# A change to a kernel

A Trainium2 kernel in raw Bass. Each change is traced through the code before it is run; then its result is given, and at the end why.

## The inputs

From the reference program:

~~~python
D_MODEL = 1024
BATCH = 1
SEQ = 1024
DEPTH = 1
MEM_LEN = 256
RW_HEADS = 8
RW_HEAD_DIM = 64
RW_WIDTH = RW_HEADS * RW_HEAD_DIM
DECAY_LORA = 64
AAA_LORA = 64
GATE_LORA = 128
RW_COLS = 3 * RW_WIDTH + DECAY_LORA + AAA_LORA + GATE_LORA
GN_EPS = 64e-5
ML_HEADS = 4
ML_HEAD_DIM = 128
ML_WIDTH = ML_HEADS * ML_HEAD_DIM
ML_CONV = 4
ML_CHUNK = 64
ML_COLS = 4 * ML_WIDTH + 2 * ML_HEADS
ML_NORM_EPS = 1e-6
IN_COLS = RW_COLS + ML_COLS + 2 * D_MODEL
D_FF = 2816
FFN_HALF = 0.5
XA_HEADS = 4
XA_HEAD_DIM = D_MODEL // XA_HEADS
NORM_EPS = 1e-5
kernel_name = "hybrid_rwkv7_mlstm_macaron_memxattn"
~~~

The reference program's inputs, by name, type and shape:

~~~text
x: float32 [1, 1024, 1024]
mem: float32 [1, 256, 1024]
ffn1_norm: float32 [1, 1024]
ffn1_w_gate: float32 [1, 1024, 2816]
ffn1_w_up: float32 [1, 1024, 2816]
ffn1_w_down: float32 [1, 2816, 1024]
mix_norm: float32 [1, 1024]
w_in: float32 [1, 1024, 5896]
rw_mu: float32 [1, 1792]
rw_w0: float32 [1, 512]
rw_w2: float32 [1, 64, 512]
rw_a0: float32 [1, 512]
rw_a2: float32 [1, 64, 512]
rw_g2: float32 [1, 128, 512]
rw_k_k: float32 [1, 512]
rw_k_a: float32 [1, 512]
rw_r_k: float32 [1, 8, 64]
rw_gn_w: float32 [1, 512]
rw_gn_b: float32 [1, 512]
ml_conv_w: float32 [1, 4, 1024]
ml_conv_b: float32 [1, 1024]
ml_i_b: float32 [1, 4]
ml_f_b: float32 [1, 4]
ml_norm: float32 [1, 512]
w_up_rw: float32 [1, 512, 1024]
w_up_ml: float32 [1, 512, 1024]
w_out: float32 [1, 1024, 1024]
xa_norm: float32 [1, 1024]
mem_norm: float32 [1, 1024]
xa_wq: float32 [1, 1024, 1024]
xa_wkv: float32 [1, 1024, 2048]
xa_wo: float32 [1, 1024, 1024]
ffn2_norm: float32 [1, 1024]
ffn2_w_gate: float32 [1, 1024, 2816]
ffn2_w_up: float32 [1, 1024, 2816]
ffn2_w_down: float32 [1, 2816, 1024]
final_norm: float32 [1024]
~~~

## The kernel

This version passes the check below. Parts that the changes do not touch are left out, as marked.

~~~python
from contextlib import ExitStack, nullcontext
import numpy as np
import concourse.bass as bass
from concourse import mybir
P = 128
D = 1024
T = 1024
KD = D // P
HALF = 512
NHALF = T // HALF
MEM = 256
FF = 2816
FFC = FF // P
PAIRS = FFC // 2
BLOCKS = 2 * (PAIRS - 1)
TAIL = 4
DOWN = ((0, 1, 2, 3, 4, 5, 20, 21, 6, 7, 8, 9, 10, 11, 12, 13, 14, 15, 16, 17, 18, 19),
        (20, 21, 13, 14, 15, 16, 17, 18, 7, 8, 9, 10, 11, 12, 19, 6, 0, 1, 2, 3, 4, 5))
KIND = (0, 1, 3, 4, 2, 5, 6)
PLACE = tuple(KIND.index(n) for n in range(7))
WD_SLOTS, WD_RAWS = (3, 0, 1, 2), 3
SEG = 128
NSEG = T // SEG
# ... lines 24 to 26 left out
MH = 4
XH = 4
RW_UNITS = 14
ML_UNITS = 16
GATES = 2 * KD
FILLS = GATES * NHALF
# ... lines 33 to 43 left out
XA_SCALE = (D // XH) ** -0.5
# ... lines 45 to 49 left out
AX_X = mybir.AxisListType.X
C_ID, C_ONES, C_HONES, C_LOW, C_UP, C_UPEQ, C_LEV = (n * P for n in range(7))
# ... lines 52 to 54 left out
C_RSC = C_SEL + MH * P
NCONST = C_RSC + 1
# ... lines 57 to 68 left out
        self.sem, self.per = sem, per
    def at(self, f, n):
        return self.sem, f * self.per + n
# ... lines 72 to 75 left out
def lo_no(q, n):
    return 4 + 7 * q + n + 1
# ... lines 78 to 89 left out
        self.sem, self.names, self.n = sem, names, len(names)
# ... lines 91 to 93 left out
    def sig(self, name):
        assert self.names[self.next % self.n] == name, (name, self.names[self.next % self.n])
        self.next += 1
        return self.sem, 1
    def at(self, name, it):
        return self.sem, (it + 1) * self.n + self.where[name]
# ... lines 100 to 111 left out
B_DVE = ["dS", "S", "yc", "ve", "g1", "g2", "g3", "y1"]
# ... lines 113 to 115 left out
M_DVE = ["arg", "P", "qe", "dmax", "rec0", "rec", "hm", "yc", "ve", "g1", "g2", "g3", "y1", "C", "N"]
M_POOL = ["kw", "dec", "ysq", "y2", "y3"]
Z_PE = ([f"u0{n}" for n in range(RC)] + ["u10", "sum0", "u11", "na0", "nr0", "u12", "u13", "sum1", "na1", "nr1"])
Z_ACT = ([f"s0{n}" for n in range(RC)] + ["g0", "g1", "ln0", "r0", "s10", "nr0", "s11", "s12", "s13", "ln1", "r1", "nr1"])
Z_DVE = (["r00", "x00", "r01", "x01", "a00", "r02", "x02", "a01", "r03", "x03", "a02", "a03",
# ... lines 121 to 127 stand in the diff
    ctx = ExitStack()
    sems = {}
    def sem(name):
# ... lines 131 to 136 left out
    zrw_d = dram("zrw_d", [RW_UNITS, P, T])
# ... lines 138 to 140 left out
    h_d = dram("h_d", [NHALF, P, HROWS * HALF])
# ... lines 142 to 147 left out
    def place(group, after, name, shape, dt=F32):
        at = top.get(group, top[after] if after else base)
# ... lines 150 to 152 left out
        return nc.alloc_sbuf_tensor_at(name, shape, dt, offset=at)
    cst = place("small", None, "cst", [P, NCONST])
# ... lines 155 to 158 left out
    mx = nc.alloc_sbuf_tensor_at("mx", [P, 4 * XH], F32, offset=top["small"] - 128)
# ... lines 160 to 166 left out
    ahi = place("ffn", "x", "ahi", [P, KD, T], F32R)
    alo = place("ffn", "x", "alo", [P, KD, T], F32R)
    edge = end // 64 * 64
# ... lines 170 to 175 left out
        at = top[first] + byte
        assert at + int(np.prod(shape[1:])) * 4 <= edge
        return nc.alloc_sbuf_tensor_at(name, shape, dt, offset=at)
    ROW = 4 * T
# ... lines 180 to 182 left out
    nt_b = nc.alloc_sbuf_tensor_at("nt_b", [P, T], F32, offset=dead)
# ... lines 184 to 187 left out
    wd_raw = [s2_t, s1_t, s4_t]
# ... lines 189 to 191 left out
        nc.alloc_sbuf_tensor_at(n, [P, RC, HALF], F32R, offset=tok_at + k * 2 * ROW)
# ... lines 193 to 237 left out
    ifr, brow, grow = (nc.alloc_sbuf_tensor_at(n, [MH, T], F32, offset=top["x"] + (k + 2) * ROW + 64)
# ... lines 239 to 248 left out
    graw = nc.alloc_sbuf_tensor_at("graw", [P, 2, KD * P], F32, offset=graw_at)
    assert top["fill"] <= edge, top["fill"] - edge
    yhi = place("merge", "common", "yhi", [P, KD, T], F32R)
    ylo = place("merge", "common", "ylo", [P, KD, T], F32R)
    top["merge"] += 2 * ROW
    ysg = nc.alloc_sbuf_tensor_at("ysg", [P, KD, T], F32, offset=top["common"] - KD * ROW)
    sg = place("merge", "common", "sg", [P, 2, 2, T])
    mo = place("merge", "common", "mo", [P, 2, T])
    h_at = top["common"] - 2 * KD * ROW
    def in_h(byte, name, shape, dt=F32):
        assert byte + int(np.prod(shape[1:])) * 4 <= 2 * KD * ROW
        return nc.alloc_sbuf_tensor_at(name, shape, dt, offset=h_at + byte)
    KB = 1024
    qT = in_h(0, "qT", [P, KD, T])
    kTx = in_h(32 * KB, "kTx", [P, KD, MEM])
# ... lines 264 to 272 stand in the diff
    memx = nc.alloc_sbuf_tensor_at("memx", [P, KD, MEM], F32, offset=edge - 8192)
    memq = nc.alloc_sbuf_tensor_at("memq", [P, 2, MEM], F32, offset=dead)
    memh = nc.alloc_sbuf_tensor_at("memh", [P, 2, MEM], F32, offset=dead + 2 * KB)
    memr = nc.alloc_sbuf_tensor_at("memr", [P, 3, MEM], F32, offset=dead + 4 * KB)
    G = [nc.alloc_psum_tensor(f"G{n}", [P, NHALF, HALF], F32) for n in range(4)]
    root_banks = ((G[2][:, 0, :], G[1][:, 0, :]), (G[1][:, 1, :], G[0][:, 1, :]))
    def flat(ap):
        return ap.rearrange("p a b -> p (a b)")
    def blocks(ap, n, odd):
        return ap.rearrange("p (q two b) -> p q two b", two=2, b=1 << n)[:, :, odd, :]
    def con(col, n=P, rows=P):
        return cst[0:rows, col:col + n]
# ... lines 285 to 314 left out
    unit_used = sem("unit_used")
# ... lines 316 to 320 left out
    f_prod = Count2(sem("f_prod"), 2 + 7 * BLOCKS + 2 * (FFC - 1))
    f_lo = Count2(sem("f_lo"), 4 + 7 * BLOCKS + 2 * FFC)
# ... lines 323 to 339 left out
    f_wd = [Count2(sem(f"f_wd{n}"), (2 * FFC - n + WD_RAWS - 1) // WD_RAWS * 16) for n in range(WD_RAWS)]
# ... lines 341 to 358 left out
    rows_made = sem("rows_made")
    gtoks_pe, gtoks_made = sem("gtoks_pe"), sem("gtoks_made")
# ... lines 361 to 382 left out
    xp_pe, xp_act, xp_dve = (Steps(sem(n), x) for n, x in (("xp_pe", XP_PE), ("xp_act", XP_ACT), ("xp_dve", XP_DVE)))
    xo_pe, xo_act, xo_dve = (Steps(sem(n), x) for n, x in (("xo_pe", XO_PE), ("xo_act", XO_ACT), ("xo_dve", XO_DVE)))
# ... lines 385 to 402 left out
        for names, n, tiles, first in stream:
# ... lines 404 to 409 left out
    class Count:
# ... lines 411 to 413 left out
        def advance(self, unit=0, act=0, dve=0, a=0, z=0, norm=0, norms=0):
            self.unit += unit
            self.act += act
            self.dve += dve
            self.a += a
            self.z += z
            self.norm += norm
            self.norms += norms
    def barrier(eng, c):
        arrive(eng, c)
        meet(eng, c)
    def arrive(eng, c):
        c.phase += 1
        eng.drain().then_inc(phase_end, 1)
    def meet(eng, c):
        eng.wait_ge(phase_end, 3 * c.phase)
# ... lines 430 to 433 left out
    def pipelined(eng, iteration, ahead=None):
        if ahead:
            ahead(0)
            iteration(0, True, False)
            with eng.Fori(1, NSEG - 1) as i:
                iteration(i, True, True)
            iteration(NSEG - 1, True, True, more=False)
        else:
            iteration(0, True, False)
            with eng.Fori(1, NSEG) as i:
                iteration(i, True, True)
        iteration(NSEG, False, True)
    def bank_act(n):
        return G[n % 2]
    def bank_dve(n):
        return G[2 + n % 2]
    @block.sync
    def _(sp):
# ... lines 452 to 476 left out
        def segment_io(i):
            more = i < NSEG - 1
# ... lines 479 to 491 left out
        def mixers_io():
# ... lines 493 to 500 left out
            for r in range(2):
                sp.wait_ge(z_out[r], (RW_UNITS // 2 + 2 * MH + 1) * 16)
# ... lines 503 to 514 left out
        def ffn(f, after):
            wg, wu, wd = (a[f"{n}{f + 1}"] for n in ("wg", "wu", "wd"))
            x_from = x_park if f else a["x"]
            def load_pair(q):
                p = (q + 2) // 2
                for r in range(2):
                    if q % 2 == 0:
                        sp.dma_start(raw[:, r, :], wg[2 * p + r]).then_inc(f_raw[0].sem, 16)
                    else:
                        sp.dma_start(xT[:, 2 * r:2 * r + 2, HALF:T],
                                     wu[2 * p + r].rearrange("p (s c) -> p s c", s=2)).then_inc(f_raw[1].sem, 16)
            def store_pair(p):
                sp.wait_ge(*f_alo.at(f, 2 * p + 2))
# ... lines 528 to 537 stand in the diff
                at = place_of(h, t)
                src, s = a_d[t // 2][:, t % 2], f_load[at // 2].sem
                if at < 6:
# ... lines 541 to 549 left out
            sp.wait_ge(*f_lo.at(f, 4))
# ... lines 551 to 553 left out
            for q in range(2, BLOCKS):
                sp.wait_ge(*f_lo.at(f, lo_no(q - 2, 5)))
# ... lines 556 to 559 left out
            last = BLOCKS - 1
            load_down(0)
            sp.wait_ge(*f_store.at(f, (PAIRS - 1) * 16))
            for n, t in ((1, 0), (3, 2), (4, 4)):
                sp.wait_ge(*f_prod.at(f, product_no(last, PLACE[n])))
                load_tile(0, t)
                load_tile(0, t + 1)
                if t < 4:
                    load_down(t // 2 + 1)
# ... lines 569 to 586 stand in the diff
                    load_tile(0, t + 13)
                if h == 1 and t == 21:
                    sp.wait_ge(*f_prod.at(f, down_no(1, j)))
# ... lines 590 to 600 left out
        for names, n, tiles, first, u0 in runs():
# ... lines 602 to 616 left out
            if names == ["wkv"]:
                for u in range(2):
                    load((u0 + u) % 2, "wkv", u, u0 + u)
                sp.wait_ge(unit_used, u0 + credit)
# ... lines 621 to 659 left out
    def _(pool):
# ... lines 661 to 665 left out
        tt = nc.gpsimd.tensor_tensor
        def copies(col):
            return con(col).unsqueeze(1).to_broadcast([P, NH, P])
        def ahead(i):
            pool.wait_ge(zs_in, i * 16 + 16)
            tt(kk[:], zs[:, 4:8, :], vbc("rw_k_k", SEG), ALU.mult).then_inc(*l_pool.sig("kkr"))
            pool.wait_ge(*l_pool.at("kkr", i))
            tt(ksq[:], kk[:], kk[:], ALU.mult).then_inc(*l_pool.sig("sq"))
        def iteration(i, front, back, more=True):
            F, B, M = f_pool, b_pool, m_pool
# ... lines 676 to 730 left out
        def ffn(f, after):
# ... lines 732 to 735 left out
            for r in range(2):
                hi = v_hi[:, 2 * r:2 * r + 2, :].rearrange("p s c -> p (s c)")
                lo = v_lo[:, 2 * r:2 * r + 2, :].rearrange("p s c -> p (s c)")
# ... lines 739 to 768 left out
        for names, n, tiles, first, u0 in runs():
# ... lines 770 to 807 left out
    def _(pe):
# ... lines 809 to 812 left out
        def tile3(dst, k, t, hi, lo, start, stop):
            wh, wl = whi[:, k, t * P:(t + 1) * P], wlo[:, k, t * P:(t + 1) * P]
            nc.tensor.matmul(dst, wh, hi, start=start, stop=False)
            nc.tensor.matmul(dst, wh, lo, start=False, stop=False)
            return nc.tensor.matmul(dst, wl, hi, start=False, stop=stop)
        def product(bank, k, tiles, hi, lo, chunk_ready=None):
# ... lines 819 to 830 left out
        def unit_ready(u):
            pe.wait_ge(split_made, u + (credit + 1))
        def act_bank(n):
            pe.wait_ge(act_free, n + (credit - 1))
        def dve_bank(n):
            pe.wait_ge(dve_free, n + (credit - 1))
# ... lines 837 to 844 left out
        def gemm(n, by, tiles=8, hi=hhi, lo=hlo, chunk_ready=None, after_first=None):
            count = c.act if by == "act" else c.dve
            def body(i, first):
                for r in range(min(n, 2)):
                    (act_bank if by == "act" else dve_bank)(i * 2 + (count + r))
                    unit_ready(i * 2 + (c.unit + r))
                    bank = (bank_act if by == "act" else bank_dve)(count + r)
                    product(bank, (c.unit + r) % 2, range(tiles), hi, lo,
                            chunk_ready if first and r == 0 else None).then_inc(unit_used, 1)
                    if first and r == 0 and after_first:
                        after_first()
            pairs(n, chunk_ready, body)
            c.advance(unit=n, act=n if by == "act" else 0, dve=n if by == "dve" else 0)
        def norm(acc, width):
            c.sq += 4
            c.norms += 1
            pe.wait_ge(*nsq_dve.at("add1", c.sq - 1))
            pe.wait_ge(consts_in, CONSTS * 16)
            dve_bank(c.dve)
            cols = min(width, HALF)
            for h in range(width // cols):
                last = nc.tensor.matmul(bank_dve(c.dve)[:, h, 0:cols], con(C_ONES), acc[:, h * cols:(h + 1) * cols],
                                        start=True, stop=True)
            last.then_inc(norm_sum, 1)
            c.dve += 1
        def norm_chunk(t):
# ... lines 871 to 899 left out
        def ffn(f, nt):
# ... lines 901 to 914 left out
            for r in range(2):
# ... lines 916 to 918 left out
                bank = G[nb] if r else G[5 - nb]
# ... lines 920 to 928 left out
            for q in range(BLOCKS):
                A, B = (G[0], G[1]) if q % 2 == 0 else (G[2], G[3])
# ... lines 931 to 934 left out
                for n, kind in enumerate(KIND):
# ... lines 936 to 946 left out
                    for t in range(RC):
                        hi, lo = ((hhi[:, t, left], hlo[:, t, left]), (t2_hi[:, t, :], t2_lo[:, t, :]),
# ... lines 949 to 955 left out
            def inner(h, j, n, hf):
                b, t = h * FFC + j, DOWN[h][j]
                k, w, cols, at = WD_SLOTS[b % 4], slice(n * P, (n + 1) * P), slice(hf * HALF, (hf + 1) * HALF), place_of(h, t)
                if at is None:
                    hi, lo = act_new[:, t % 2, 0, cols], act_new[:, t % 2, 1, cols]
                elif at < 6:
                    hi, lo = atile[:, at, 0, cols], atile[:, at, 1, cols]
                else:
                    hi, lo = hhi[:, at - 6, cols], hlo[:, at - 6, cols]
# ... lines 965 to 1003 left out
        def ahead(i):
            pe.wait_ge(*f_dve.at("Q", i - 1))
            pe.wait_ge(*l_act.at("ad", i))
            for r in range(RC):
                nc.tensor.matmul(G[1][:, 0, r * P:(r + 1) * P], loraw[0:HD, 0, r * P:(r + 1) * P], lora[0:HD, :],
                                 start=True, stop=True)
                last = nc.tensor.matmul(G[1][:, 1, r * P:(r + 1) * P], loraw[HD:P, 0, r * P:(r + 1) * P],
                                        lora[HD:P, :], start=True, stop=True)
            last.then_inc(*l_pe.sig("lora"))
        made = [0]
        def fill(n):
            for _ in range(n):
                f, at = divmod(made[0], 3 * KD)
                t, way = divmod(at, 3)
                k = f % 2
                if at == 0:
                    if f == 0:
                        for q in range(MH):
                            pe.wait_ge(hq_part[q], 16)
                    if f == GATES:
                        pe.wait_ge(hq_in, 16)
                    pe.wait_ge(gw_in[k], (f // 2 + 1) * 16)
                    pe.wait_ge(ev_made, f + 1)
                last = nc.tensor.matmul(G[3][:, 1, :], gw[:, k, way == 2, t * P:(t + 1) * P],
                                        hq[:, t + (way == 1) * KD, :], start=at == 0, stop=at == 3 * KD - 1)
                if at == 3 * KD - 1:
                    last.then_inc(fill_made, 1)
                made[0] += 1
        unit = 3 * KD
# ... lines 1033 to 1039 left out
        assert sum(sum(x.values()) for x in slots) + 2 * unit == FILLS * unit
        def iteration(i, front, back, more=True):
            F, B, M = f_pe, b_pe, m_pe
            j = i - 1
            g0, g1, g2, m0, m1 = G[0], G[1], G[2], G[3][:, 0, :], G[3][:, 1, :]
# ... lines 1045 to 1226 left out
        def merge():
            def output_chunk(t):
                pe.wait_ge(y_lo, t + 1)
            def half(i, r, n, first):
# ... lines 1231 to 1236 left out
                bank = bank_dve(c.dve + n) if r == 0 else bank_act(c.act + n)
# ... lines 1238 to 1240 left out
                if n == 1:
                    last.then_inc(unit_used, 1)
# ... lines 1243 to 1246 left out
            c.advance(unit=KD, act=KD, dve=KD)
        def keys_values():
            with pe.Fori(0, KD // 2) as i:
                for r in range(2):
                    act_bank(i * 2 + (c.act + r))
                    unit_ready(i * 2 + (c.unit + r))
                    for t in range(KD):
                        last = tile3(bank_act(c.act + r)[:, 0, 0:MEM], (c.unit + r) % 2, t, memhi[:, t, :],
# ... lines 1255 to 1260 stand in the diff
                    for h in range(2):
                        unit_ready(i * 4 + (c.unit + 2 * r + h))
                        k = (c.unit + h) % 2
                        for m in range(2):
                            rows, dst = slice(m * P, (m + 1) * P), bank_act(c.act + r)[:, m, 0:2 * P]
                            for n in range(KD // 2):
                                t, cols = h * (KD // 2) + n, slice(n * 2 * P, (n + 1) * 2 * P)
                                nc.tensor.matmul(dst, memhi[:, t, rows], whi[:, k, cols], start=t == 0, stop=False)
                                nc.tensor.matmul(dst, memhi[:, t, rows], wlo[:, k, cols], start=False, stop=False)
                                last = nc.tensor.matmul(dst, memlo[:, t, rows], whi[:, k, cols], start=False,
# ... lines 1271 to 1326 stand in the diff
        gemm(4, "act", hi=ahi, lo=alo, chunk_ready=norm_chunk, after_first=lambda: norm(nt_b[:], T))
        c.norm += 4
        norm(memr[:, 2, :], MEM)
# ... lines 1330 to 1339 stand in the diff
        c = Count()
        act.sem_inc(act_free, credit)
# ... lines 1342 to 1346 left out
        def park_tokens():
            act.wait_ge(*nh_dve.at("l1", c.norm - 1))
            for q in range(NHALF):
                for n, src in enumerate((hhi, hlo)):
                    dst = h_d[q][:, n * KD * HALF:(n + 1) * KD * HALF].rearrange("p (k t) -> p k t", k=KD)
                    act.dma_start(dst, src[:, :, q * HALF:(q + 1) * HALF].bitcast(F32)).then_inc(h_out, 16)
            act.wait_ge(nrm_made, 1)
            act.dma_start(h_d[:, :, 2 * KD * HALF:].rearrange("q p t -> p q t"),
# ... lines 1355 to 1357 left out
        def output_ready(u):
            act.wait_ge(unit_used, u + (credit + 1))
        def split_chunks(gain, hi, ready, park=False):
            for k in range(KD):
# ... lines 1362 to 1365 left out
                if gain:
                    activation(hi[:, k, :], x_, ACT.Copy, scale=v1(gain, k)).then_inc(*nh_act.sig(f"c{k % 2}"))
# ... lines 1368 to 1371 left out
        def residual(gain, hi, park=False):
# ... lines 1373 to 1376 left out
        def norm_root(ms, r):
# ... lines 1378 to 1382 left out
            activation(r, r, ACT.Exp, scale=-0.5).then_inc(norm_r, 1)
            c.advance(norms=1, dve=1)
        def mem_norm():
# ... lines 1386 to 1390 left out
            for k in range(KD):
                act.wait_ge(*mh_dve.at(f"h{k % 2}", k // 2))
                activation(memhi[:, k, :], memh[:, k % 2, :], ACT.Copy).then_inc(*mh_act.sig(f"c{k % 2}"))
        def last_columns():
# ... lines 1395 to 1402 left out
            def root(hf):
# ... lines 1404 to 1406 left out
                activation(zr[:, 1, hf, :], zr[:, 1, hf, :], ACT.Exp, scale=-0.5).then_inc(*z_act.sig(f"r{hf}"))
            def copy_root(hf):
# ... lines 1409 to 1411 left out
                activation(zt[:, 1, :], root_banks[hf][0], ACT.Copy).then_inc(*z_act.sig(f"nr{hf}"))
# ... lines 1413 to 1415 left out
            for k in range(2):
                activation(xT[:, k, :], xT[:, k, :], ACT.Copy, scale=v1("final_norm", k)).then_inc(*z_act.sig(f"g{k}"))
# ... lines 1418 to 1420 left out
            for n in range(1, RC):
                square(1, n)
# ... lines 1423 to 1429 stand in the diff
                src = (a11, s2_t[:], a12, s3_t[:], s1_t[:], a22, s4_t[:])[kind]
                if kind in (0, 2, 5):
# ... lines 1432 to 1436 left out
                elif n < 4:
                    act.wait_ge(unit_used, c.unit + 2 + credit)
# ... lines 1439 to 1444 stand in the diff
                    act.wait_ge(*down_free(f, b - 4))
                elif b:
                    act.wait_ge(*f_prod.at(f, product_no(BLOCKS - 1, b + 3)))
                else:
                    act.wait_ge(*f_prod.at(f, 2))
                activation(v_hi[:, WD_SLOTS[b % 4], :], wd_raw[b % WD_RAWS][:], ACT.Copy).then_inc(f_hi.sem, 1)
            def gate(p):
                for m, r in enumerate((1, 0) if p else (0, 1)):
                    act.wait_ge(*f_gs.at(f, 4 * p + m + 1))
                    activation(gs[:, r, :], gs[:, r, :], silu).then_inc(f_ready.sem, 1)
            def output_hi(p):
                if p:
                    act.wait_ge(*f_store.at(f, 16 * p))
                else:
                    act.wait_ge(*f_tlo.at(f, 4))
                for m, r in enumerate((1, 0) if p else (0, 1)):
                    act.wait_ge(*f_gs.at(f, 4 * p + m + 3))
                    activation(act_new[:, r, 0, :], gs[:, r, :], ACT.Copy).then_inc(f_ready.sem, 1)
            if f:
                act.wait_ge(unit_used, c.unit + credit)
            for need, dst, rows, cols in ((2, t1_hi, slice(0, RC), slice(0, HALF)), (3, t3_hi, slice(0, RC), slice(HALF, T)),
                                          (4, t2_hi, slice(RC, KD), slice(HALF, T))):
                act.wait_ge(*f_traw.at(f, need * RC))
                activation(dst[:], xT[:, rows, cols], ACT.Copy).then_inc(f_thi.sem, 1)
# ... lines 1469 to 1474 left out
            activation(hhi[:, 0:RC, HALF:T], xT[:, RC:KD, 0:HALF], ACT.Copy).then_inc(f_thi.sem, 1)
            for q in range(BLOCKS):
# ... lines 1477 to 1481 left out
                activation(xT[:, 0, 0:HALF], G[q % 2 * 2][:, 0, :], ACT.Copy).then_inc(f_snap.sem, 1)
                if q < BLOCKS - 1:
                    take_hi(q + 1, 0)
                if q % 2 == 0:
                    output_hi(q // 2)
                else:
                    gate((q + 1) // 2)
                if q < BLOCKS - 1:
# ... lines 1490 to 1493 left out
            output_hi(PAIRS - 1)
# ... lines 1495 to 1498 left out
                act.wait_ge(*nsq_dve.at(f"add{k % 2}", c.sq + k // 2 - 1))
                activation(nsq[:, k % 2, :], xT[:, k, :], ACT.Square).then_inc(*nsq_act.sig(f"sq{k % 2}"))
# ... lines 1501 to 1507 stand in the diff
                    square(1)
                if b == FFC + 1:
                    square(2)
                if b == FFC + 3:
# ... lines 1512 to 1515 left out
            act.wait_ge(*f_prod.at(f, down_no(1, FFC - TAIL - 1)))
# ... lines 1517 to 1535 left out
        def project_ml():
            with act.Fori(0, MH) as i:
                for r in range(2):
                    act.wait_ge(*cv_dve.at(f"t3{r}", i))
                    po_free(r, i + c.z)
                    activation(po[:, r, :], pd[:, r, :], ACT.Silu).then_inc(silu_made, 1)
# ... lines 1542 to 1547 left out
            act.dma_start(grow[:], ifs[MH:2 * MH, :]).then_inc(x_in, 16)
# ... lines 1549 to 1582 left out
        def ahead(i, gate=True):
            act.wait_ge(zs_in, i * 16 + 16)
            activation(lora[0:HD, :], zs[0:HD, 12, :], ACT.Tanh).then_inc(*l_act.sig("th"))
            activation(lora[HD:P, :], zs[HD:P, 12, :], ACT.Copy).then_inc(*l_act.sig("ad"))
            act.wait_ge(*l_pe.at("lora", i))
            for r in range(RC):
                last = activation(dec[:, r, 1:DEC], G[1][:, 0, r * P:(r + 1) * P], ACT.Tanh, scale=0.5,
                                  bias=hw0[:, r:r + 1])
            last.then_inc(*l_act.sig("tw"))
            for r in range(RC):
                last = activation(ga[:, r, :], G[1][:, 1, r * P:(r + 1) * P], ACT.Tanh, scale=0.5,
                                  bias=hw0[:, RC + r:RC + r + 1])
            last.then_inc(*l_act.sig("ta"))
            if gate:
                ahead_gate(i)
        def iteration(i, front, back, more=True):
            F, B, M = f_act, b_act, m_act
            j = i - 1
            g0, g1, g2, m0, m1 = G[0], G[1], G[2], G[3][:, 0, :], G[3][:, 1, :]
# ... lines 1602 to 1607 left out
            if back:
                act.wait_ge(*b_pe.at("U", j))
                activation(Un[:].rearrange("p (e r) v -> p e (r v)", e=2), g2[:, :, 0:RC * HD], ACT.Copy,
                           scale=-1.0).then_inc(*B.sig("Un"))
            if front:
# ... lines 1613 to 1615 left out
                activation(flat(rinv[:]), flat(rinv[:]), ACT.Exp, scale=-0.5,
                           bias=cst[:, C_RSC:C_RSC + 1]).then_inc(*F.sig("rinv"))
# ... lines 1618 to 1682 left out
            activation(flat(gout[:]), g2[:, 0, :], ACT.Copy).then_inc(*F.sig("gev"))
            if more:
                ahead_gate(i + 1)
        def mlstm_rows():
            act.wait_ge(dve_seq, ROWS_SEQ + 1)
            activation(arow[:], grow[:], ACT.Abs).then_inc(act_seq, 1)
            act.wait_ge(act_seq, c.seq + 1)
            activation(nrow[:], arow[:], ACT.Exp, scale=-1.0).then_inc(act_seq, 1)
            act.wait_ge(act_seq, c.seq + 2)
            activation(nrow[:], nrow[:], ACT.Ln, bias=1.0).then_inc(act_seq, 1)
            c.seq += 3
        def split_load(src, hi):
            for k in range(KD):
                if k == RC:
                    act.wait_ge(yr_out, (NSEG + 1) * 16)
                act.dma_start(ysg[:, k, :], src[k]).then_inc(y_in[k], 16)
            for k in range(KD):
                act.wait_ge(y_in[k], 16)
                activation(hi[:, k, :], ysg[:, k, :], ACT.Copy).then_inc(y_hi, 1)
        def merge():
            def load_gates(i, r):
                act.wait_ge(ev_out[r], (i + (FILLS - KD) // 2 + 2) * 16)
                for n in range(2):
                    act.dma_start(sg[:, r, n, :], gates_d[1 - n, i * 2 + r]).then_inc(sg_in[r], 16)
            act.wait_ge(ev_made, FILLS + 1)
            for r in range(2):
                load_gates(0, r)
            def chunks(i, more):
                for r in range(2):
                    act.wait_ge(sg_in[r], i * 32 + 32)
                    activation(sg[:, r], sg[:, r], ACT.Sigmoid).then_inc(*mg_act.sig(f"s{r}"))
                    act.wait_ge(*mg_dve.at(f"mo{r}", i))
                    activation(hhi[:, i * 2 + r, :], mo[:, r, :], ACT.Copy).then_inc(*mg_act.sig(f"h{r}"))
                    if more:
                        load_gates(i + 1, r)
            with act.Fori(0, KD // 2 - 1) as i:
                chunks(i, True)
            chunks(KD // 2 - 1, False)
            c.advance(unit=KD, act=KD, dve=KD)
        def key_weights(u):
            k, at = (c.unit + u) % 2, c.unit + u
            if u < 2:
                act.wait_ge(raw_in[k], (at // 2 + 1) * 16)
                src = raw[:, k, :]
            else:
                act.wait_ge(kv_in[u - 2], 16)
                src = rawkv[:, u - 2, :]
            if u == 0:
                act.wait_ge(split_made, at + credit)
            act.wait_ge(unit_used, at + (credit - 1))
# ... lines 1733 to 1738 stand in the diff
                if u < KD:
                    activation(kTx[:, u, :], bank_act(c.act + u)[:, 0, 0:MEM], ACT.Copy).then_inc(act_free, 1)
                elif u % 2:
# ... lines 1742 to 1767 stand in the diff
        for dst, src in const_loads:
            act.dma_start(dst, src).then_inc(consts_in, 16)
        act.wait_ge(vec_in, 16)
# ... lines 1771 to 1773 left out
        ffn(0, "mix_norm", hhi)
        norm_root(nms_a[:], nrm[:])
        park_tokens()
        act.dma_start(cst[:, C_HONES:NCONST], a["consts"][:, C_HONES:NCONST]).then_inc(consts_in, 16)
        project_rw()
        project_ml()
        barrier(act, c)
# ... lines 1781 to 1784 left out
        barrier(act, c)
        pipelined(act, iteration, ahead)
        act.wait_ge(ym_out, (NSEG + 1) * 16)
        barrier(act, c)
        split_load(y_d, yhi)
        merge()
        act.wait_ge(unit_used, c.unit + credit)
        for k in range(KD):
            act.dma_start(xT[:, k, :], x_park[:, k, :]).then_inc(xc_in[k], 16)
        residual("xa_norm", ahi)
# ... lines 1795 to 1799 left out
        c.advance(unit=KD, act=KD)
        for u in range(2):
# ... lines 1802 to 1810 stand in the diff
            act.wait_ge(*z_pool.at(f"m1{k}", -1))
            act.dma_start(out[k][:, HALF:T], xT[:, k, HALF:T]).then_inc(store, 16)
        act.wait_ge(store, 4 * KD * 16)
    @block.vector
    def _(dve):
# ... lines 1816 to 1820 left out
        tt, ts, stt = nc.vector.tensor_tensor, nc.vector.tensor_scalar, nc.vector.scalar_tensor_tensor
# ... lines 1822 to 1825 left out
        def output_ready(u):
            dve.wait_ge(unit_used, u + (credit + 1))
# ... lines 1828 to 1832 left out
        def split_chunk(k, gain, hi, lo, t):
            if gain:
                dve.wait_ge(*nh_act.at(f"c{k % 2}", c.norm + k // 2))
# ... lines 1836 to 1845 left out
        def residual(scale, gain, hi, lo, t, loaded=None):
            def ready(k):
# ... lines 1848 to 1851 left out
                stt(x_, flat(bank_dve(c.dve + k)[:]), scale, x_, ALU.mult, ALU.add).then_inc(dve_free, 1)
# ... lines 1853 to 1855 left out
        def norm_root(width, ms, r, t):
# ... lines 1857 to 1859 left out
            ts(ms, src_ps, 1.0 / D, EPS, ALU.mult, ALU.add).then_inc(norm_ms, 1)
# ... lines 1861 to 1953 left out
        def ffn(f, gain, hi, lo, nt):
# ... lines 1955 to 1977 left out
            def output_lo(p):
                for m, r in enumerate((1, 0) if p else (0, 1)):
                    dve.wait_ge(*f_ready.at(f, 4 * p + m + 3))
                    tt(act_new[:, r, 1, :], gs[:, r, :], act_new[:, r, 0, :].bitcast(F32),
                       ALU.subtract).then_inc(f_alo.sem, 1)
# ... lines 1983 to 2002 left out
            for q in range(BLOCKS):
                A, B = (G[0], G[1]) if q % 2 == 0 else (G[2], G[3])
# ... lines 2005 to 2148 left out
        def iteration(i, front, back):
            F, B, M = f_dve, b_dve, m_dve
            j = i - 1
            g0, g1, g2, m0, m1 = G[0], G[1], G[2], G[3][:, 0, :], G[3][:, 1, :]
# ... lines 2153 to 2277 left out
            tt(flat(Uf[:]), flat(Ur[:]).bitcast(F32), flat(g0[:]), ALU.add).then_inc(*F.sig("Uf"))
# ... lines 2279 to 2308 left out
        def split_load(hi, lo):
            for k in range(KD):
                dve.wait_ge(y_hi, k + 1)
                tt(lo[:, k, :], ysg[:, k, :], hi[:, k, :].bitcast(F32), ALU.subtract).then_inc(y_lo, 1)
        def merge():
            S = mg_dve
            with dve.Fori(0, KD // 2) as i:
                for r in range(2):
                    output_ready(i * 2 + (c.unit + r))
                    dve.wait_ge(*mg_act.at(f"s{r}", i))
                    dve.wait_ge(*S.at(f"l{r}", i - 1))
                    banks = [bank_act(c.act + n) if r else bank_dve(c.dve + n) for n in range(2)]
                    tt(mo[:, r, :], sg[:, r, 0, :], flat(banks[0][:]), ALU.mult).then_inc(*S.sig(f"p{r}"))
                    tt(sg[:, r, 1, :], sg[:, r, 1, :], flat(banks[1][:]), ALU.mult).then_inc(*S.sig(f"q{r}"))
                    dve.wait_ge(*S.at(f"q{r}", i))
                    dve.sem_inc(act_free if r else dve_free, 2)
                    tt(mo[:, r, :], mo[:, r, :], sg[:, r, 1, :], ALU.add).then_inc(*S.sig(f"mo{r}"))
                    dve.wait_ge(*mg_act.at(f"h{r}", i))
# ... lines 2327 to 2352 stand in the diff
            dve.wait_ge(xc_in[k], 16)
        def x_reloaded(k):
            dve.wait_ge(xc_in[k], 3 * 16)
        split_chunks("ffn1_norm", hhi, hlo, nt_b[:], x_loaded)
        ffn(0, "mix_norm", hhi, hlo, nt_b[:])
        norm_root(T, nms_a[:], nrm[:], nt_b[:])
# ... lines 2359 to 2368 left out
        dve.sem_inc(rows_made, 1)
# ... lines 2370 to 2380 left out
        barrier(dve, c)
# ... lines 2382 to 2393 left out
        def queries(first, n):
            for k in range(first, first + n):
                output_ready(c.unit)
                tt(qT[:, k, :], flat(bank_act(c.act)[:]), nrx[:], ALU.mult).then_inc(act_free, 1)
                c.advance(unit=1, act=1)
# ... lines 2399 to 2404 left out
        def key_weights(u):
            k, at = (first_kv + u) % 2, first_kv + u
            dve.wait_ge(hi_made, at + (credit + 1))
            src = raw[:, k, :] if u < 2 else rawkv[:, u - 2, :]
            tt(wlo[:, k, :], src, whi[:, k, :].bitcast(F32), ALU.subtract).then_inc(split_made, 1)
# ... lines 2410 to 2421 stand in the diff
def constants():
    c = np.zeros((P, NCONST), np.float32)
    p, f = np.arange(P)[:, None], np.arange(P)[None, :]
    c[:, C_ID:C_ID + P] = p == f
# ... lines 2426 to 2487 left out
~~~

## The check

Each version is built for the chip and then run in the instruction-level simulator with its race detector on. The run must end, and the outputs must be finite and agree with the reference within bounds. A version can fail by a data race, a semaphore race, a deadlock, NaN or inf, wrong values, a read of memory that it has not written, or a refusal by the build. The simulator fills memory that was never written with NaN and refuses most reads of bytes that still belong to an earlier tile.

## Change 1, to the kernel above

~~~diff
--- before.py
+++ after.py
@@ -121,7 +121,7 @@
           "r10", "ms0", "x10", "t0", "v0", "n0", "dg0", "a10", "r11", "x11", "a11", "m02", "r12", "x12", "m03", "a12",
           "r13", "x13", "m04", "a13", "m05", "ms1", "m06", "t1", "v1", "n1", "dg1", "m07"] + [f"m1{k}" for k in range(2, KD)])
 Z_POOL = ["m00", "m01", "m10", "m11"]
-XP_PE, XP_ACT, XP_DVE = ["S"], ["q", "e"], ["mx", "nmx", "r", "p"]
+XP_PE, XP_ACT, XP_DVE = ["S"], ["e"], ["mx", "nmx", "r", "p"]
 XO_PE, XO_ACT, XO_DVE = ["T", "O"], ["pt", "hi"], ["lo"]
 ROWS_SEQ, ROWS_ACT = 11, 2
 def layer_kernel(nc, a, out):
@@ -264,9 +264,8 @@
     vx = in_h(40 * KB, "vx", [P, 2, D])
     memhi = in_h(48 * KB, "memhi", [P, KD, MEM], F32R)
     memlo = in_h(56 * KB, "memlo", [P, KD, MEM], F32R)
-    qs = in_h(48 * KB, "qs", [P, KD, SEG])
-    sx = in_h(52 * KB, "sx", [P, XH, MEM])
-    px = in_h(56 * KB, "px", [P, XH, MEM])
+    sx = nc.alloc_sbuf_tensor_at("sx", [P, XH, MEM], F32, offset=edge - 8192)
+    px = nc.alloc_sbuf_tensor_at("px", [P, XH, MEM], F32, offset=edge - 4096)
     pxt = in_h(60 * KB, "pxt", [P, XH, 2, SEG])
     rawkv = nc.alloc_sbuf_tensor_at("rawkv", [P, 2 * KD - 2, KD * P], F32, offset=top["x"])
     assert top["x"] + (2 * KD - 2) * KD * P * 4 <= top["ffn"]
@@ -528,10 +527,7 @@
                 sp.dma_start(a_d[p], act_new[:].bitcast(F32)).then_inc(f_store.sem, 16)
             def load_down(b):
                 h, j = divmod(b, FFC)
-                if b < WD_RAWS:
-                    sp.wait_ge(*f_lo.at(f, lo_no(BLOCKS - 1, PLACE[(1, 4, 6)[b]])))
-                else:
-                    sp.wait_ge(*f_lo.at(f, lo_no(BLOCKS, b - WD_RAWS)))
+                sp.wait_ge(*f_lo.at(f, lo_no(BLOCKS - 1, PLACE[(1, 4, 6)[b]])))
                 sp.dma_start(wd_raw[b % WD_RAWS][:], wd[DOWN[h][j]][:, h * HALF:(h + 1) * HALF]).then_inc(
                     f_wd[b % WD_RAWS].sem, 16)
             def load_tile(h, t):
@@ -569,18 +565,14 @@
             sp.wait_ge(*f_prod.at(f, product_no(last, 5)))
             for t in range(6, 10):
                 load_tile(0, t)
-            load_down(3)
             sp.wait_ge(*f_prod.at(f, product_no(last, 6)))
             for t in range(10, 13):
                 load_tile(0, t)
             sp.wait_ge(*f_alo.at(f, 2 * PAIRS))
             for k in range(RC):
                 load_x(k)
-            for b in range(4, 2 * FFC):
-                load_down(b)
+            for b in range(6, 2 * FFC):
                 h, j = divmod(b - 6, FFC)
-                if b < 6:
-                    continue
                 t = DOWN[h][j]
                 if h == 0 and t < 7:
                     sp.wait_ge(*f_prod.at(f, down_no(0, j)))
@@ -1255,6 +1247,9 @@
                                      memlo[:, t, :], t == 0, t == KD - 1)
                     last.then_inc(unit_used, 1)
             c.advance(unit=KD, act=KD)
+            act_bank(c.act + 1)
+            scores(0)
+            scores(1)
             with pe.Fori(0, KD // 4) as i:
                 for r in range(2):
                     act_bank(i * 2 + (c.act + r))
@@ -1271,56 +1266,60 @@
                                                         stop=t == KD - 1)
                         last.then_inc(unit_used, 1)
             c.advance(unit=KD, act=KD // 2)
-        def attend(i, front, back):
-            g0, g1, g2, g3 = G
-            j = i - 1
-            if back:
-                pe.wait_ge(*xp_dve.at("p", j))
-                for h in range(XH):
-                    for m in range(2):
-                        last = nc.tensor.transpose(flat(g1[:])[:, (2 * h + m) * P:(2 * h + m + 1) * P],
-                                                   px[:, h, m * P:(m + 1) * P], con(C_ID))
-                last.then_inc(*xo_pe.sig("T"))
-            if front:
-                pe.wait_ge(*xp_act.at("e", i - 1))
-                pe.wait_ge(*xp_act.at("q", i))
-                for h in range(XH):
-                    for n in range(2):
-                        last = nc.tensor.matmul(flat(g0[:])[:, h * MEM:(h + 1) * MEM], qs[:, 2 * h + n, :],
-                                                kTx[:, 2 * h + n, :], start=n == 0, stop=n == 1)
-                last.then_inc(*xp_pe.sig("S"))
-            if back:
-                pe.wait_ge(*xo_act.at("pt", j))
-                pe.wait_ge(*xo_dve.at("lo", j - 1))
-                for n in range(KD):
-                    for m in range(2):
-                        last = nc.tensor.matmul(flat(g2[:])[:, n * P:(n + 1) * P], vx[:, m, n * P:(n + 1) * P],
-                                                pxt[:, n // 2, m, :], start=m == 0, stop=m == 1)
-                last.then_inc(*xo_pe.sig("O"))
-        ffn(0, nt_b[:])
-        gemm(RW_UNITS, "act", chunk_ready=norm_chunk, after_first=lambda: norm(nt_b[:], T))
-        c.norm += 4
-        gemm(2 * MH, "act")
-        gemm(1, "act")
-        gemm(2 * MH, "act")
-        act_bank(c.act)
-        pe.wait_ge(rows_made, 1)
-        for n in range(NSEG):
-            last = nc.tensor.matmul(bank_act(c.act)[:, 0, n * MH:(n + 1) * MH], grow[:, n * SEG:(n + 1) * SEG],
-                                    cst[0:MH, C_ID:C_ID + MH], start=True, stop=True)
-        last.then_inc(gtoks_pe, 1)
-        c.act += 1
-        arrive(pe, c)
-        fill(2 * unit)
-        meet(pe, c)
-        barrier(pe, c)
-        ahead(0)
-        for i in range(NSEG):
-            iteration(i, True, i > 0, more=i < NSEG - 1)
-        iteration(NSEG, False, True)
-        assert made[0] == FILLS * unit
-        meet(pe, c)
-        merge()
+        def scores(i):
+            bank, cols = bank_dve(c.dve + i), slice(i * SEG, (i + 1) * SEG)
+            if i < 2:
+                dve_bank(c.dve + i)
+            else:
+                pe.wait_ge(*xp_act.at("e", i - 2))
+            for h in range(XH):
+                for n in range(2):
+                    last = nc.tensor.matmul(flat(bank[:])[:, h * MEM:(h + 1) * MEM], qT[:, 2 * h + n, cols],
+                                            kTx[:, 2 * h + n, :], start=n == 0, stop=n == 1)
+            last.then_inc(*xp_pe.sig("S"))
+        def weighted(i):
+            pe.wait_ge(*xp_dve.at("p", i))
+            pe.wait_ge(*xo_act.at("pt", i - 1))
+            for h in range(XH):
+                for m in range(2):
+                    last = nc.tensor.transpose(flat(G[0][:])[:, (2 * h + m) * P:(2 * h + m + 1) * P],
+                                               px[:, h, m * P:(m + 1) * P], con(C_ID))
+            last.then_inc(*xo_pe.sig("T"))
+        def mixed(i):
+            pe.wait_ge(*xo_act.at("pt", i))
+            pe.wait_ge(*xo_dve.at("lo", i - 1))
+            for n in range(KD):
+                for m in range(2):
+                    last = nc.tensor.matmul(flat(G[1][:])[:, n * P:(n + 1) * P], vx[:, m, n * P:(n + 1) * P],
+                                            pxt[:, n // 2, m, :], start=m == 0, stop=m == 1)
+            last.then_inc(*xo_pe.sig("O"))
+        def attention():
+            def output_half(u, h, tiles):
+                cols = slice(h * HALF, (h + 1) * HALF)
+                if tiles[0] == 0:
+                    unit_ready(c.unit + u)
+                    if h == 0:
+                        pe.wait_ge(*xp_act.at("e", NSEG - 2 + u))
+                    pe.wait_ge(*xo_dve.at("lo", NSEG - 1 if h else NSEG // 2 - 1))
+                for t in tiles:
+                    last = tile3(bank_dve(c.dve + u)[:, h, :], (c.unit + u) % 2, t, ahi[:, t, cols], alo[:, t, cols],
+                                 t == 0, t == KD - 1)
+                if h == 1:
+                    last.then_inc(unit_used, 1)
+            act_bank(c.act + 1)
+            for i in range(NSEG):
+                weighted(i)
+                if i + 2 < NSEG:
+                    scores(i + 2)
+                elif i + 2 == NSEG:
+                    output_half(0, 0, range(KD))
+                else:
+                    output_half(1, 0, range(0, 2))
+                mixed(i)
+            output_half(1, 0, range(2, KD))
+            for u in range(2):
+                output_half(u, 1, range(KD))
+            c.advance(unit=2, dve=2)
         def merged_chunk(t):
             pe.wait_ge(*mg_dve.at(f"l{t % 2}", t // 2))
         gemm(KD, "dve", chunk_ready=merged_chunk)
@@ -1330,10 +1329,8 @@
         gemm(KD - 4, "act", hi=ahi, lo=alo)
         pe.wait_ge(*mh_dve.at("l1", 3))
         keys_values()
-        barrier(pe, c)
-        pipelined(pe, attend)
-        barrier(pe, c)
-        gemm(KD, "dve", hi=ahi, lo=alo)
+        attention()
+        gemm(KD - 2, "dve", hi=ahi, lo=alo)
         ffn(1, nt_b[:])
     @block.scalar
     def _(act):
@@ -1423,7 +1420,7 @@
             root(1)
             copy_root(1)
         def ffn(f, gain, hi):
-            silu = ACT.Silu
+            silu, wd = ACT.Silu, a[f"wd{f + 1}"]
             def take_hi(q, n):
                 a11, a12, a21, a22 = weight_blocks(q)
                 kind = KIND[n]
@@ -1439,6 +1436,11 @@
                 else:
                     act.wait_ge(*f_prod.at(f, 2 if n == 6 else 1))
                 activation(slot(True, n), src, ACT.Copy).then_inc(f_hi.sem, 1)
+            def load_down(b):
+                h, j = divmod(b, FFC)
+                act.wait_ge(*f_lo.at(f, lo_no(BLOCKS, b - WD_RAWS)))
+                act.dma_start(wd_raw[b % WD_RAWS][:], wd[DOWN[h][j]][:, h * HALF:(h + 1) * HALF]).then_inc(
+                    f_wd[b % WD_RAWS].sem, 16)
             def down_hi(b):
                 act.wait_ge(*f_wd[b % WD_RAWS].at(f, (b // WD_RAWS + 1) * 16))
                 if b >= 4:
@@ -1501,7 +1503,11 @@
             def chunk_hi(k):
                 if gain:
                     activation(hi[:, k, :], xT[:, k, :], ACT.Copy, scale=v1(gain, k)).then_inc(*nh_act.sig(f"c{k % 2}"))
+            load_down(3)
+            load_down(4)
             for b in range(3, 2 * FFC):
+                if b + 2 < 2 * FFC:
+                    load_down(b + 2)
                 down_hi(b)
                 if b == FFC - 1:
                     square(0)
@@ -1733,6 +1739,8 @@
             activation(whi[:, k, :], src, ACT.Copy).then_inc(hi_made, 1)
         def keys_values():
             for u in range(2 * KD):
+                if u == KD:
+                    exponentials(0)
                 output_ready(c.unit + u)
                 if u + 2 < 2 * KD:
                     key_weights(u + 2)
@@ -1742,26 +1750,29 @@
                     n = (u - KD) // 2
                     activation(vx[:, :, n * 2 * P:(n + 1) * 2 * P], bank_act(c.act + KD + n)[:, :, 0:2 * P],
                                ACT.Copy).then_inc(act_free, 1)
+                if u == KD + 1:
+                    exponentials(1)
             c.advance(unit=2 * KD, act=KD + KD // 2)
-        def attend(i, front, back):
-            g0, g1, g2, g3 = G
-            j = i - 1
-            if front:
-                act.wait_ge(*xp_pe.at("S", i - 1))
-                activation(qs[:], qT[:, :, bass.ds(i * SEG, SEG)], ACT.Copy).then_inc(*xp_act.sig("q"))
-            if back:
-                act.wait_ge(*xo_pe.at("T", j))
-                activation(pxt[:].rearrange("p h m t -> p (h m t)"), flat(g1[:]), ACT.Copy).then_inc(*xo_act.sig("pt"))
-            if front:
-                act.wait_ge(*xp_dve.at("nmx", i))
-                for h in range(XH):
-                    last = activation(sx[:, h, :], flat(g0[:])[:, h * MEM:(h + 1) * MEM], ACT.Exp, scale=XA_SCALE,
-                                      bias=mx[:, XH + h:XH + h + 1], accum_out=mx[:, 2 * XH + h:2 * XH + h + 1])
-                last.then_inc(*xp_act.sig("e"))
-            if back:
-                act.wait_ge(*xo_pe.at("O", j))
-                activation(ahi[:, :, bass.ds(j * SEG, SEG)], flat(g2[:]).rearrange("p (k t) -> p k t", k=KD),
+        def exponentials(i):
+            act.wait_ge(*xp_dve.at("nmx", i))
+            for h in range(XH):
+                last = activation(sx[:, h, :], flat(bank_dve(c.dve + i)[:])[:, h * MEM:(h + 1) * MEM], ACT.Exp,
+                                  scale=XA_SCALE, bias=mx[:, XH + h:XH + h + 1],
+                                  accum_out=mx[:, 2 * XH + h:2 * XH + h + 1])
+            last.then_inc(*xp_act.sig("e"))
+        def attention():
+            def output_hi(i):
+                act.wait_ge(*xo_pe.at("O", i))
+                activation(ahi[:, :, i * SEG:(i + 1) * SEG], flat(G[1][:]).rearrange("p (k t) -> p k t", k=KD),
                            ACT.Copy).then_inc(*xo_act.sig("hi"))
+            for i in range(NSEG):
+                if i:
+                    output_hi(i - 1)
+                act.wait_ge(*xo_pe.at("T", i))
+                activation(pxt[:].rearrange("p h m t -> p (h m t)"), flat(G[0][:]), ACT.Copy).then_inc(*xo_act.sig("pt"))
+                if 1 < i + 1 < NSEG:
+                    exponentials(i + 1)
+            output_hi(NSEG - 1)
         act.dma_start(vec[:], a["vecs"]).then_inc(vec_in, 16)
         for k in range(KD):
             act.dma_start(xT[:, k, :], a["x"][:, k, :]).then_inc(xc_in[k], 16)
@@ -1802,9 +1813,7 @@
             key_weights(u)
         act.wait_ge(act_free, c.act + credit)
         keys_values()
-        barrier(act, c)
-        pipelined(act, attend)
-        barrier(act, c)
+        attention()
         residual("ffn2_norm", hhi, park=True)
         ffn(1, None, None)
         for k in range(2):
@@ -2327,26 +2336,36 @@
                     tt(hlo[:, i * 2 + r, :], mo[:, r, :], hhi[:, i * 2 + r, :].bitcast(F32),
                        ALU.subtract).then_inc(*S.sig(f"l{r}"))
             c.advance(unit=KD, act=KD, dve=KD)
-        def attend(i, front, back):
-            S, (g0, g1, g2, g3) = xp_dve, G
-            j = i - 1
-            if front:
-                dve.wait_ge(*xp_pe.at("S", i))
-                nc.vector.reduce_max(mx[:, 0:XH], flat(g0[:]).rearrange("p (h m) -> p h m", h=XH),
-                                     AX_X).then_inc(*S.sig("mx"))
-                dve.wait_ge(*S.at("mx", i))
-                ts(mx[:, XH:2 * XH], mx[:, 0:XH], -XA_SCALE, None, ALU.mult).then_inc(*S.sig("nmx"))
-                dve.wait_ge(*xp_act.at("e", i))
-                nc.vector.reciprocal(mx[:, 3 * XH:4 * XH], mx[:, 2 * XH:3 * XH]).then_inc(*S.sig("r"))
-                dve.wait_ge(*S.at("r", i))
-                dve.wait_ge(*xo_pe.at("T", j))
-                tt(px[:], sx[:], mx[:, 3 * XH:4 * XH].unsqueeze(2).to_broadcast([P, XH, MEM]),
-                   ALU.mult).then_inc(*S.sig("p"))
-            if back:
-                dve.wait_ge(*xo_act.at("hi", j))
-                cols = bass.ds(j * SEG, SEG)
-                tt(alo[:, :, cols], flat(g2[:]).rearrange("p (k t) -> p k t", k=KD), ahi[:, :, cols].bitcast(F32),
+        def maximum(i):
+            dve.wait_ge(*xp_pe.at("S", i))
+            nc.vector.reduce_max(mx[:, 0:XH], flat(bank_dve(c.dve + i)[:]).rearrange("p (h m) -> p h m", h=XH),
+                                 AX_X).then_inc(*xp_dve.sig("mx"))
+            dve.wait_ge(*xp_dve.at("mx", i))
+            ts(mx[:, XH:2 * XH], mx[:, 0:XH], -XA_SCALE, None, ALU.mult).then_inc(*xp_dve.sig("nmx"))
+        def shares(i):
+            dve.wait_ge(*xp_act.at("e", i))
+            nc.vector.reciprocal(mx[:, 3 * XH:4 * XH], mx[:, 2 * XH:3 * XH]).then_inc(*xp_dve.sig("r"))
+        def probabilities(i):
+            dve.wait_ge(*xp_dve.at("r", i))
+            dve.wait_ge(*xo_pe.at("T", i - 1))
+            tt(px[:], sx[:], mx[:, 3 * XH:4 * XH].unsqueeze(2).to_broadcast([P, XH, MEM]),
+               ALU.mult).then_inc(*xp_dve.sig("p"))
+        def attention():
+            def output_lo(i):
+                dve.wait_ge(*xo_act.at("hi", i))
+                cols = slice(i * SEG, (i + 1) * SEG)
+                tt(alo[:, :, cols], flat(G[1][:]).rearrange("p (k t) -> p k t", k=KD), ahi[:, :, cols].bitcast(F32),
                    ALU.subtract).then_inc(*xo_dve.sig("lo"))
+            for i in range(NSEG):
+                if i:
+                    output_lo(i - 1)
+                if i + 1 < NSEG:
+                    if i:
+                        shares(i + 1)
+                    probabilities(i + 1)
+                if i + 2 < NSEG:
+                    maximum(i + 2)
+            output_lo(NSEG - 1)
         dve.wait_ge(vec_in, 16)
         step(ts(hw0[:], vec[:, VCOL["rw_w0"]:VCOL["rw_w0"] + 2 * RC], 0.5, None, ALU.mult))
         def x_loaded(k):
@@ -2410,12 +2429,19 @@
         first_kv = c.unit + 1
         key_weights(0)
         queries(7, 1)
-        for u in range(1, 2 * KD):
+        for u in range(1, KD + 2):
+            key_weights(u)
+        maximum(0)
+        shares(0)
+        probabilities(0)
+        maximum(1)
+        for u in range(KD + 2, KD + 4):
+            key_weights(u)
+        shares(1)
+        for u in range(KD + 4, 2 * KD):
             key_weights(u)
         c.advance(unit=2 * KD, act=KD + KD // 2)
-        barrier(dve, c)
-        pipelined(dve, attend)
-        barrier(dve, c)
+        attention()
         residual(1.0, "ffn2_norm", hhi, hlo, nt_b[:])
         ffn(1, None, None, None, nt_b[:])
     ctx.close()
~~~

### Trace

1. The diff, hunk by hunk:
 - `XP_ACT` loses "q", so the counter has one step per segment.
 - `qs` is removed, and `sx` and `px` move to `edge - 8192` and `edge - 4096`.
 - SP `load_down` keeps only the `b < WD_RAWS` wait, and SP's calls for b = 3 to 43 go.
 - PE `keys_values` gains `act_bank(c.act + 1)`, `scores(0)` and `scores(1)`.
 - The large PE hunk (-1271,56 +1266,60) replaces `attend` with `scores`, `weighted`, `mixed` and `attention`. It also carries minus signs on `ffn(0, nt_b[:])` through `merge()`.
 - The PE tail swaps two barriers and `pipelined` for `attention()`, and `gemm(KD` becomes `gemm(KD - 2`.
 - ACT gains `load_down` on `wd_raw`/`f_wd`, `exponentials` and `attention`, and drops its barriers.
 - DVE gains `maximum`, `shares`, `probabilities` and `attention`, and drops its barriers.

2. `sx` and `px` sizes: XH * MEM * 4 = 4 * 256 * 4 = 4096 bytes each. They cover `edge - 8192` to `edge`, exactly `memx` (KD * MEM * 4 = 8192 bytes). Does `exponentials(0)` write `sx` while `memx` is still read? It waits for `nmx` 0, which waits for "S" 0. PE issues that after `pe.wait_ge(*mh_dve.at("l1", 3))`, the last split of the memory chunks. The normalised chunks are complete by then, so the overlay holds.

3. `load_down` on ACT. For b = 3 the wait is `lo_no(20, 0)` = 4 + 140 + 1 = 145, the low split of down block 0, and `wd_raw[0]` is its raw buffer. Inside the loop at b = 3, `load_down(5)` waits for `lo_no(20, 2)` = 147. That needs the high split of block 2, which comes before this loop. At b = 20, `load_down(22)` waits for the split of block 19, whose `down_hi` was issued on the previous trip. The last load is b = 43, at trip 41. `f_wd[0]` gets SP's 16 for block 0 and ACT's 16 for block 3, and the second is issued only after the first block was consumed. No circular wait appears here.

4. Statistics columns. Can `maximum(1)` overwrite `mx[:, XH:2 * XH]` while `exponentials(0)` reads it as bias? `shares(0)` sits before it on DVE and waits for "e" 0. For segment 2, `shares(1)` precedes `maximum(2)`. In `attention` at i = 1, `shares(2)` precedes `maximum(3)`. At i = 0 no `shares` runs, but `shares(1)` already ran in the key-weight stretch. The counter order mx, nmx, r, p per segment also holds: 0 entire, then mx 1, nmx 1, r 1, p 1, mx 2, nmx 2.

5. `sx` reuse. `exponentials(1)` writes `sx` after `nmx` 1, which DVE issues after `probabilities(0)`, and VectorE is strict FIFO. The DVE wait on "mx" 1 also comes after that `tt`, and the Trainium skill describes a pipeline flush before the next operation starts. `px` reuse is closed by `dve.wait_ge(*xo_pe.at("T", i - 1))`.

6. PSUM banks in attention. `weighted` writes `G[0]` and waits for "pt" i - 1. `mixed` writes `G[1]` and waits for "lo" i - 1. Scores alternate over G[2] and G[3], with "e" i - 2 before reuse. `output_half(0, 0)` at i = 6 waits for "e" 6, the last reader of its bank, and `output_half(1, 0)` at i = 7 waits for "e" 7. The first output half needs segments 0 to 3 of `alo`, covered by "lo" 3; the second waits for "lo" 7. Each closes by a printed wait.

7. Unit totals: `output_half` increments `unit_used` once per unit at h = 1, giving 2, then `c.advance(unit=2, dve=2)` and `gemm(KD - 2, ...)` gives 6. The sum is 8, what `residual` on DVE consumes.

8. The large PE hunk again. Are the deleted top-level calls restored elsewhere? The removed lines include `ffn(0, nt_b[:])`, `gemm(RW_UNITS, ...)`, three further gemms, the `gtoks_pe` transposes, `arrive`/`fill`/`meet`, `barrier(pe, c)`, `ahead(0)`, the segment loop and `merge()`. The added lines hold only four function definitions. Offsets: the hunk maps 1271 to 1266 (-5), adds 4 lines net (-1), and the next hunk maps 1330 to 1329 (-1). No unseen line can sit between to restore them, and nothing in another hunk adds them.

9. The PE queue after the change. Following the function definitions, its first visible top-level work is `gemm(KD, "dve", chunk_ready=merged_chunk)`. With a fresh count it waits for `dve_free` at credit - 1 and `split_made` at credit + 1. Its `chunk_ready` then waits for `mg_dve.at("l0", 0)`. That step is signalled only by DVE's `merge()`, in `tt(hlo[:, i * 2 + r, :], ...)`.

10. Can DVE reach `merge()`? Its list still begins with `split_chunks("ffn1_norm", ...)` and `ffn(0, "mix_norm", ...)`. ACT also still runs `ffn(0, "mix_norm", hhi)`, where `down_hi` and `take_hi` wait on `f_prod.at(f, ...)` with f = 0. Even the first snapshot copies `G[q % 2 * 2]`, a product of PE. The matmuls of that block come only from PE's `ffn(0, ...)`, now never called. PE's `ffn(1, ...)` comes last on its queue, behind the blocked gemm. SP's `load_tile(0, t)` stretch waits for `f_prod.at(f, product_no(last, ...))` too.

11. Is any escape left through barriers? DVE and ACT keep `barrier(...)` before the segment loop, while PE has lost every `arrive` and `barrier`. `meet` waits for `phase_end` at `3 * c.phase`, so even past the feed-forward block the count would be one arrival short.

12. Could something else surface earlier? The Python stays well formed: `scores` is defined before `keys_values` is called, and `ahead`, `fill` and `merge` on PE are merely unused. PE reads no missing operand before blocking. The new attention code is never reached, so its races or values cannot show first.

13. Weighing: the attention rewrite itself holds on the printed lines, but PE's call list lost the first feed-forward block through the merge. PE waits for DVE's merge, while ACT, SP and DVE wait for PE's first products. This cycle is certain on every schedule. The forecast is that the kernel stops without finishing.

Verdict before the run: it deadlocks (chance of passing: 3 in 100).

### Result

The version deadlocked.

~~~text
DeadlockException: Deadlock detected!
simulate(): machine quiescent with 59 timeline(s) still parked — deadlock:
  core 0 I-10219: parked on SemWait { wait: SyncWait { sync_type: semaphore, id: 168, ant_name: Some("norm_sum"), wait_mode: sem_ge_imm, wait_value: Some(1), wait_reg: None }, receive_overhead_ns: 7 }
  core 0 I-1118: parked on SemWait { wait: SyncWait { sync_type: semaphore, id: 147, ant_name: Some("f_gs"), wait_mode: sem_ge_imm, wait_value: Some(1), wait_reg: None }, receive_overhead_ns: 35 }
[cut]
~~~

## Trying a fix

Step 8 found it. `norm_sum` at 1 is raised only by PE's `norm`, whose first call was deleted; `f_gs` at 1 fits the starved `ffn(0)`. The list is cut. The whole deleted call list must return before `gemm(KD, "dve", ...)`.

~~~diff
--- before.py
+++ after.py
@@ -1321,4 +1321,28 @@
                 output_half(u, 1, range(KD))
             c.advance(unit=2, dve=2)
+        ffn(0, nt_b[:])
+        gemm(RW_UNITS, "act", chunk_ready=norm_chunk, after_first=lambda: norm(nt_b[:], T))
+        c.norm += 4
+        gemm(2 * MH, "act")
+        gemm(1, "act")
+        gemm(2 * MH, "act")
+        act_bank(c.act)
+        pe.wait_ge(rows_made, 1)
+        for n in range(NSEG):
+            last = nc.tensor.matmul(bank_act(c.act)[:, 0, n * MH:(n + 1) * MH], grow[:, n * SEG:(n + 1) * SEG],
+                                    cst[0:MH, C_ID:C_ID + MH], start=True, stop=True)
+        last.then_inc(gtoks_pe, 1)
+        c.act += 1
+        arrive(pe, c)
+        fill(2 * unit)
+        meet(pe, c)
+        barrier(pe, c)
+        ahead(0)
+        for i in range(NSEG):
+            iteration(i, True, i > 0, more=i < NSEG - 1)
+        iteration(NSEG, False, True)
+        assert made[0] == FILLS * unit
+        meet(pe, c)
+        merge()
         def merged_chunk(t):
             pe.wait_ge(*mg_dve.at(f"l{t % 2}", t // 2))
~~~

PE again produces the first feed-forward block, the projections, its barrier arrivals, the segments and the merge, with the counts of the passing kernel. The new attention then runs for the first time. Its printed bank, `sx`, `px` and statistics waits close, and two plus six output units make eight. The remaining risk is a fault that the deadlock hid: the `memx` overlay, or ACT's `load_down` against left-out DVE lines. Chance of passing: 85 in 100.

The patched version passed the check.

The run confirms that the restored call list ends the deadlock; the patched version was not run on a chip. The patch cures the fault: the lines return in their old order, and the new attention stays whole, so no overlap or part of the change is given up. "Only PE's `norm`" and "first call" hold for the printed lines; PE's `ffn` is partly left out, so there both are guesses.

## Why change 1 failed

The deciding rule, that a semaphore wait passes only if its increments are issued, comes from the code and the message. Before the change, PE's own call list supplied them: `ffn(0, nt_b[:])` came first among its printed top-level calls, and PE's first `gemm(KD, "dve", ...)` stood behind its `merge()`. The Trainium skill's page on debugging hangs names unsatisfiable waits as a cause, so a chip would hang too (not run).

The trace in hindsight. The forecast was right. Step 8 decided it, and steps 9 and 10 gave the cycle; the deadlock and the two printed waits fit it, though no printed wait is tied to PE.

One step is overstated. Step 5 cites "a pipeline flush before the next operation starts". The Trainium skill's VectorE page adds that a next operation which is not held starts earlier, and that the flush is no data-visibility fence. The `sx` order therefore rests on in-order execution and the later "mx" and "nmx" steps. The patched version keeps it.

Steps 2, 9 and 10 lean partly on left-out lines: `mem_norm`, the body of `product`, and most of the feed-forward code. Which wait PE parks on first is not settled by the message. Step 11's missing `phase_end` arrival is real but was not reached; the patched version restores those barriers. Steps 2 to 7 found no fault, and the passing run of the patched version agrees.

To carry over. When a diff replaces a long run of code in one engine's program, list the deleted top-level calls as well as the functions, and check that each semaphore the other engines still wait on keeps its incrementer.
